# A change to a kernel

A Trainium2 kernel in raw Bass. Each change is traced through the code before it is run; then its result is given, and at the end why.

## The inputs

From the reference program:

~~~python
D_MODEL = 1024
BATCH = 1
SEQ = 256
DEPTH = 2
N_MIXERS = 2
N_RWKV_LAYERS = (DEPTH + 1) // 2
N_ATTN_LAYERS = DEPTH // 2
RMS_EPS = 1e-6
N_MOD = 6
RWKV_HEAD = 64
RWKV_HEADS = D_MODEL // RWKV_HEAD
D_DECAY_LORA = 64
D_AAA_LORA = 64
D_GATE_LORA = 128
RWKV_GN_EPS = 64e-5
N_DIRS = 2
N_SHIFT_MIX = 6
ATTN_GROUPS = ((128, 1), (512, 4), (2048, 16))
N_GROUPS = len(ATTN_GROUPS)
ATTN_HEADS = 8
ATTN_HEAD_DIM = D_MODEL // ATTN_HEADS
QKV_WIDTH = N_GROUPS * 3 * ATTN_HEADS * ATTN_HEAD_DIM
Q_BLOCK = 64
NEG_INF = -1e30
N_EXPERT_GROUPS = 4
EXPERTS_PER_GROUP = 8
TOP_K_INNER = 2
D_EXPERT = D_MODEL // 4
PLE_DIM = 256
HEAD_DIM = 64
DIFF_HEADS = 4
DSA_HEADS = 8
IDX_HEADS = 8
IDX_DIM = 64
TOPK_MAX = 256
N_GROUPS_2 = 4
TOP_K_IN_GROUP = 2
D_EXPERT_2 = 256
ROPE_THETA = 500000.0
ROT_DIM = HEAD_DIM // 4
Q_BLOCK_2 = 128
LN_EPS = 1e-5
NEG_INF_2 = -1e30
ALPHA = (2 * DEPTH) ** 0.25
BETA = (8 * DEPTH) ** -0.25
DIFF_WIDTH = DIFF_HEADS * 2 * HEAD_DIM
def setup_inputs(seed=0):
    out = dict(first_inputs(seed))
    for name, value in second_inputs(seed + 1).items():
        if name != "x":
            out[name + "_2"] = value
    return out
def setup_inputs(seed=0):
    import zlib
    import numpy as np
    out = dict(_drawn_inputs(seed))
    spreads = {}
    factors = {'norm_tm_g': 3.221,
     'rw_ln_w': 4.915,
     'rw_ln_b': 5.738,
     'moe_router_g_b': 4.126,
     'moe_router_e_b': 4.551,
     'diff_subln_g_2': 8.0,
     'ln1_g_2': 3.022,
     'ln1_b_2': 2.935,
     'b_route_group_2': 8.0,
     'b_route_expert_2': 6.328,
     'ln2_g_2': 3.303,
     'ln2_b_2': 3.112}
    for name, (base, spread) in spreads.items():
        noise = np.random.default_rng([zlib.crc32(name.encode()), seed]).standard_normal(out[name].shape)
        drawn = base * np.exp(spread * noise) if base else spread * noise
        out[name] = __import__('jax').numpy.asarray(drawn.astype(out[name].dtype))
    for name, factor in factors.items():
        out[name] = (out[name] * factor).astype(out[name].dtype)
    return out
~~~

## The kernel

This version passes the check below. Parts that the changes do not touch are left out, as marked.

~~~python
import math
from contextlib import ExitStack
import numpy as np
import concourse.bass as bass
from concourse import mybir
F32 = mybir.dt.float32
I32 = mybir.dt.int32
ALU = mybir.AluOpType
ACT = mybir.ActivationFunctionType
X = mybir.AxisListType.X
MUL, ADD, SUB, MAX = ALU.mult, ALU.add, ALU.subtract, ALU.max
P = 128
# ... lines 13 to 28 left out
GROUPS = ((128, 1), (512, 4), (2048, 16))
# ... lines 30 to 43 left out
ROT = 16
THETA = 500000.0
# ... lines 46 to 49 left out
        self.sem, self.base = sem, 0
# ... lines 51 to 56 left out
        self.sem, self.n = sem, 0
# ... lines 58 to 152 left out
def make_core(nc, ctx, a):
# ... lines 154 to 175 left out
    k.ps = ctx.enter_context(nc.psum_tensor("ps", [P, 8, HALF], F32))
# ... lines 177 to 184 left out
        Signal(sem(n)) for n in ("small_landed", "early_landed", "router_landed", "stored"))
# ... lines 186 to 189 left out
        Signal(sem(n)) for n in ("ada_read", "ada_made", "ada_moved", "ada_rows", "lora_landed", "norm_ready", "ada_landed"))
# ... lines 191 to 193 left out
        Signal(sem(name)) for name in (
            "columns_moved", "rotated", "turned_in", "features_moved", "index_made", "index_moved", "units_scored",
            "units_scaled", "units_exp", "units_mixed", "units_turned", "units_moved", "units_valued", "units_out",
            "branch_ready"))
# ... lines 198 to 204 left out
        Signal(sem(name)) for name in (
            "slots_built", "gated_built", "tokens_taken", "taken_by_scalar", "taken_by_vector", "turned", "hidden_moved",
            "gated_moved", "silu_ready", "hidden_ready", "out_half", "out_moved0", "out_moved1"))
    (k.route_logits, k.route_turned, k.route_ranks, k.route_steps, k.route_exp, k.route_rows, k.route_constants,
     k.embed_turned, k.embed_ready, k.gates_ready) = (
        Signal(sem(name)) for name in (
            "route_logits", "route_turned", "route_ranks", "route_steps", "route_exponents", "route_rows", "route_constants",
            "embed_turned", "embed_ready", "gates_ready"))
    k.over_landed = [sem(f"overflow_landed{i}") for i in range(2 * DEPTH)]
    k.over_turn = [sem(f"overflow_turn{i}") for i in range(2 * DEPTH)]
    (k.mix_products, k.job_made, k.job_moved, k.masked, k.prepared, k.gram_ready, k.inverse_ready,
     k.inverse_t_ready, k.x_ready, k.values_ready, k.solved_ready, k.state_ready, k.factors_ready, k.output_copied,
     k.sums_ready, k.exponents_ready) = (
        [Signal(sem(f"{name}{z}")) for z in range(2)] for name in (
            "mix_products", "job_made", "job_moved", "masked", "prepared", "gram_ready", "inverse_ready",
            "inverse_t_ready", "x_ready", "values_ready", "solved_ready", "state_ready", "factors_ready", "output_copied",
            "sums_ready", "exponents_ready"))
    (k.squares_ready, k.bonus_ready, k.variance_ready, k.roots_ready, k.output_ready) = (
        Signal(sem(name)) for name in ("squares_ready", "bonus_ready", "variance_ready", "roots_ready",
                                       "output_ready"))
# ... lines 225 to 297 left out
def bank(k, b, n=1):
# ... lines 299 to 408 left out
def opening_phase(k, b):
# ... lines 410 to 421 left out
    inv = (np.float32(1.0) / np.float32(THETA) ** (np.arange(0, ROT, 2, dtype=np.float32) / np.float32(ROT)))
# ... lines 423 to 434 left out
    with k.nc.Block() as block:
# ... lines 436 to 489 left out
        def _(vec):
# ... lines 491 to 493 left out
            for j in range(ROT // 2):
                k.vec_chain.mark(vec.memset(freq[:, j:j + 1], float(inv[j])))
# ... lines 496 to 589 left out
def to_features_phase(k, src, dst, rows, end, norm=None, loaded=0, first=None):
# ... lines 591 to 594 left out
    with k.nc.Block() as block:
# ... lines 596 to 599 left out
        def _(act):
# ... lines 601 to 604 left out
            for s in range(shared, rows):
                t = k.ps[:, s // 2, (s % 2) * T:(s % 2 + 1) * T]
                if norm is None:
                    k.act_chain.mark(act.activation(dst[:, s, :], t, ACT.Copy))
# ... lines 609 to 752 left out
def rwkv_project_phase(k, b):
# ... lines 754 to 759 left out
    with k.nc.Block() as block:
# ... lines 761 to 768 left out
        def _(act):
# ... lines 770 to 772 left out
            for j, dst in enumerate((b.rT, b.kT, b.v)):
# ... lines 774 to 777 left out
                act.activation(dst, bank(k, 4 * (j % 2), 4).rearrange("p (t d) -> p t d", t=dst.shape[1]),
                               ACT.Copy).then_inc(k.act_done.sem, 1)
            act.wait_ge(k.ada_made.sem, k.ada_made.at(4))
            act.activation(k.gate_row[:, :, :], v3(bank(k, 4, 4), 2, D), ACT.Copy).then_inc(k.ada_moved.sem, 1)
# ... lines 782 to 784 left out
            act.activation(b.ta, k.ps[:, 1, 0:T], ACT.Copy).then_inc(k.act_done.sem, 1)
# ... lines 786 to 906 left out
    k.ada_rows.close(1)
    k.ada_landed.close(64)
    k.act_done.close(6)
    k.vec_done.close(24)
    k.pe_done.close(5)
    for sig in (k.squares_ready, k.roots_ready):
        sig.close(1)
def rwkv_jobs():
    place, made, moved, settled, turn = {}, [0, 0], [0, 0], {}, 0
    for n in range(-1, NB + 1):
        order = []
        if n + 1 < NB:
            order += [(kind, z, n + 1, 2) for kind in ("decay", "rate") for z in range(2)]
        if 0 <= n < NB:
            order += [(kind, z, n, 1) for kind in ("at", "bt", "kt") for z in range(2)]
        if 0 <= n < NB:
            order.append(("bonus", 0, n, 1))
        if n > 0:
            order += [("gate", z, n - 1, 1) for z in range(2)]
        for kind, z, q, moves in order:
            d = turn % 2
            turn += 1
            before = moved[d]
            made[d] += 1
            moved[d] += moves
            place[kind, z, q] = (d, made[d], moved[d], before)
        settled[n] = tuple(moved)
    return place, made, settled
def rwkv_mix_phase(k, b):
    c = Carver(k.region, k.region_w, b.end)
    s = Carver(k.arena, SLOTS * SLOT, b.arena_at)
    w2, a2, g2, blk, stage, tri, id2, cols = b.w2, b.a2, b.g2, b.blk, b.stage, b.tri, b.id2, b.cols
    MC = 2 * CHUNKS
    per_set = lambda car, n: v3(car.take(2 * n), 2, n)
    arts = s.take(2 * 2 * 2 * 2 * T).rearrange("p (b z w t) -> p b z w t", b=2, z=2, w=2)
    lq = s.take(2 * 8 * 3 * CH).rearrange("p (z o w n) -> p z o w n", z=2, o=8, w=3)
    mk = s.take(2 * 8 * 2 * CH).rearrange("p (z o w n) -> p z o w n", z=2, o=8, w=2)
    aw = s.take(2 * 8 * 2 * CH).rearrange("p (z o w n) -> p z o w n", z=2, o=8, w=2)
    ktok = s.take(2 * 8 * CH).rearrange("p (z o n) -> p z o n", z=2, o=8)
    inv_x = s.take(2 * 2 * 8 * CH)
    inv, xb = (v.rearrange("p (z o n) -> p z o n", z=2, o=8) for v in (inv_x[:, 0:1024], inv_x[:, 1024:2048]))
    wg = inv_x.rearrange("p (z o w n) -> p z o w n", z=2, o=8, w=2)
    invT = s.take(2 * 8 * CH).rearrange("p (z o n) -> p z o n", z=2, o=8)
    eneg = per_set(s, 2 * T)
    btT, ktT = (c.take(2 * 2 * T).rearrange("p (z m t) -> p z m t", z=2, m=2) for _ in range(2))
    rrk = c.take(2 * T)
    sums = per_set(c, 2 * T)
    ein = c.take(2 * MC * (CH + 1)).rearrange("p (z o n) -> p z o n", z=2, o=MC)
    rate, kd, prod = (per_set(c, 2 * T) for _ in range(3))
    ysb = c.take(2 * TILES * FS)
    extra = c.take(2 * TILES * FS)
    st = c.take(2 * 3 * 2 * CH).rearrange("p (z i m n) -> p z i m n", z=2, i=3, m=2)
    pts = c.take(2 * 2 * MC).rearrange("p (b z o) -> p b z o", b=2, z=2)
    bonus = v3(c.take(3 * 16), 3, 16)
    var, mean = c.take(16), c.take(16)
    og = v3(k.xT[:, :, :].rearrange("p k t -> p (k t)"), TILES, D)
    n_small = 16 * len(b.later)
    out_of = lq[:, :, :, 0].rearrange("p z (c o) n -> p z c o n", c=2)
    phi = invT.rearrange("p z (c o) n -> p z c o n", c=2)
    half = lambda i: slice(i * CH, (i + 1) * CH)
    order = lambda z: range(CHUNKS) if z == 0 else range(CHUNKS - 1, -1, -1)
# ... lines 968 to 977 stand in the diff
        eng.wait_ge(sig.sem, sig.at(count))
    def job_made(eng, kind, z, n):
        d, made, _, _ = place[kind, z, n]
        reached(eng, k.job_made[d], made)
    def job_moved(eng, kind, z, n):
        d, _, moved, _ = place[kind, z, n]
        reached(eng, k.job_moved[d], moved)
    def job_bank(kind, z, n):
        return k.ps[:, 4 * place[kind, z, n][0] + 3, :]
    def move_done(kind, z, n):
        return k.job_moved[place[kind, z, n][0]].sem
    def masks(z):
        return tri[:, z].rearrange("p (a w) n -> p a (w n)", a=1).to_broadcast([P, 8, 2 * CH])
    def features(q):
        return slice(q * FS, (q + 1) * FS)
    def row(j, q):
        return b.ln[:, j:j + 1, features(q)].to_broadcast([P, 2 * TILES, FS])
    def per_head(ap):
        return ap.rearrange("p (h n) -> p h n", n=HN)
    def bc_head(ap, n):
        return ap.rearrange("p (h a) -> p h a", a=1).to_broadcast([P, n, HN])
    with k.nc.Block() as block:
        @block.sync
        def _(sp):
            for z in range(2):
                reached(sp, k.output_copied[z], 2 * NB)
                job_made(sp, "gate", z, NB - 1)
            n = k.starts["rwo"] + WHILE_FINISHING
            assert not {2, 3} & {at for at, _, _ in k.slots[k.starts["rwo"]:n]}
            issue(k, sp, n)
        @block.gpsimd
        def _(pool):
            link = lambda ins: k.pool_chain.link(pool, ins)
            link(pool.memset(ein[:, 0, :, 0:1], 1.0))
            link(pool.memset(ein[:, 1, :, CH:CH + 1], 1.0))
            pool.sem_inc(k.pool_done.sem, 1)
        @block.tensor
        def _(pe):
            def job_start(kind, z, n):
                d, _, _, before = place[kind, z, n]
                if before:
                    reached(pe, k.job_moved[d], before)
                return job_bank(kind, z, n)
            def job_end(mm, kind, z, n):
                mm.then_inc(k.job_made[place[kind, z, n][0]].sem, 1)
            def lora(kind, z, n):
                out = job_start(kind, z, n)
                w, t = (w2, b.tw) if kind == "decay" else (a2, b.ta)
                for m in range(2):
                    mm = pe.matmul(out[:, m * T:(m + 1) * T], w[half(z), (2 * n + m) * P:(2 * n + m + 1) * P], t[half(z), :],
                                   start=True, stop=True)
                job_end(mm, kind, z, n)
            def to_tokens(kind, z, n):
                out = job_start(kind, z, n)
                for m in range(2):
                    for tile in range(TILES):
                        if kind == "at":
                            src = arts[:, n % 2, z, 0, m * T + tile * P:m * T + (tile + 1) * P]
                        else:
                            src = (btT if kind == "bt" else ktT)[:, z, m, tile * P:(tile + 1) * P]
                        at_ = (m * TILES + tile) * P
# ... lines 1039 to 1046 left out
            def bonus_sums(n):
                out = job_start("bonus", 0, n)
                reached(pe, k.bonus_ready, n + 1)
# ... lines 1050 to 1069 left out
            def inverses(z, bank_, lhsT, rhs, first):
                for o in range(8):
                    for cp in range(2):
                        mm = pe.matmul(k.ps[half(cp), bank_, o * CH:(o + 1) * CH], lhsT(half(cp), o), rhs(half(cp), o),
                                       start=first and o == 0, stop=True, skip_group_check=True)
                done(mm, z)
            inv_ = lambda z: lambda h, o: inv[h, z, o]
            invT_ = lambda z: lambda h, o: invT[h, z, o]
            xb_ = lambda z: lambda h, o: xb[h, z, o]
            one_ = lambda h, o: id2[h, :]
            def x_products(z):
                for o in range(8):
                    for cp in range(2):
                        mm = pe.matmul(k.ps[half(cp), 4 * z + 2, o * CH:(o + 1) * CH], lq[half(cp), z, o, 0], inv[half(cp), z, o],
# ... lines 1084 to 1097 left out
            def solved(z):
                for o in range(8):
                    for cp in range(2):
                        at = (o % 4) * 2 * CH
                        mm = pe.matmul(k.ps[half(cp), 4 * z + o // 4, at:at + 2 * CH], invT[half(cp), z, o],
# ... lines 1103 to 1119 left out
                    for m in range(2):
                        for tile in range(TILES):
                            for cp, par in pair:
                                o = place_of(par, m, tile)
                                at = (m * TILES + tile) * 2 * CH
                                mm = pe.matmul(k.ps[half(par), 4 * z + cp, at:at + 2 * CH], wg[half(cp), z, o, 0],
                                               lq[half(cp), z, o, 1:3].rearrange("p w n -> p (w n)"), start=True, stop=True)
                done(mm, z)
            def hop(n, z, i):
                reached(pe, k.state_ready[z], 3 * n + i)
                ch = order(z)[i]
                tile, cp = ch // 2, ch % 2
                for m in range(2):
                    for par in range(2):
                        at = (m * TILES + tile) * CH
                        mm = pe.matmul(k.ps[half(par), 4 * z + 2 + cp, at:at + CH], phi[half(par), z, cp, m * TILES + tile],
                                       st[half(par), z, i - 1, m], start=False, stop=True, skip_group_check=True)
                done(mm, z)
            def outputs(n, z):
                reached(pe, k.factors_ready[z], 2 * (n + 1))
                for par in range(2):
                    for m in range(2):
                        for tile in range(TILES):
                            o = place_of(par, m, tile)
                            for term in range(2):
                                for cp in range(2):
                                    lhsT = mk[half(cp), z, o, 1] if term else lq[half(cp), z, o, 1]
                                    rhs = value(n, par, m, tile, cp) if term else wg[half(cp), z, o, 1]
                                    at = (m * TILES + tile) * CH
                                    mm = pe.matmul(k.ps[half(cp), 4 * z + par, at:at + CH], lhsT, rhs,
                                                   start=(m == 0 and tile == 0 and term == 0), stop=True, skip_group_check=True)
                done(mm, z)
            def state_outputs(n, z):
                reached(pe, k.state_ready[z], 3 * (n + 1))
                products(pe, z, n, Y)
                for i in range(1, CHUNKS):
                    ch = order(z)[i]
                    tile, cp = ch // 2, ch % 2
                    for m in range(2):
                        for par in range(2):
                            at = (m * TILES + tile) * CH
                            mm = pe.matmul(k.ps[half(cp), 4 * z + par, at:at + CH], out_of[half(par), z, cp, m * TILES + tile],
                                           st[half(par), z, i - 1, m], start=False, stop=True, skip_group_check=True)
                done(mm, z)
            pe.wait_ge(k.small_landed.sem, k.small_landed.at(n_small))
            for kind in ("decay", "rate"):
                for z in range(2):
                    lora(kind, z, 0)
            for d in range(2):
                reached(pe, k.job_moved[d], settled[-1][d])
            for n in range(NB):
                p, more = n + 1, n + 1 < NB
                for z in range(2):
                    reached(pe, k.prepared[z], n + 1)
                    if n:
                        reached(pe, k.output_copied[z], 2 * n)
                    grams(n, z, btT, (4 * z, 4 * z + 1))
                for z in range(2):
                    if n:
                        reached(pe, k.state_ready[z], 3 * n)
                    grams(n, z, ktT, (4 * z + 2, 4 * z + 3))
# ... lines 1181 to 1187 stand in the diff
                    lora("decay", 0, p)
                    lora("decay", 1, p)
                for i in range(1, 6):
                    for z in range(2):
                        reached(pe, k.inverse_ready[z], 5 * n + i)
                        x_products(z)
                        if i == 2:
                            to_tokens("at", z, n)
                        elif i == 3:
                            to_tokens("kt", z, n)
                    for z in range(2):
                        reached(pe, k.x_ready[z], 5 * n + i)
                        if i > 1:
# ... lines 1201 to 1207 stand in the diff
                        elif i == 2:
                            to_tokens("bt", z, n)
                        elif i == 3 and z == 0:
                            bonus_sums(n)
                        elif i == 4 and n:
                            gate(z, n - 1)
                for z in range(2):
                    mixed_values(n, z)
                for z in range(2):
                    reached(pe, k.inverse_t_ready[z], 5 * n + 5)
                    reached(pe, k.values_ready[z], n + 1)
                    job_moved(pe, "at", z, n)
                    solved(z)
                for z in range(2):
                    reached(pe, k.solved_ready[z], 2 * (n + 1))
                    job_moved(pe, "bt", z, n)
                    job_moved(pe, "kt", z, n)
                    reached(pe, k.job_moved[z], settled[n][z])
                    state_terms(n, z)
                for z in range(2):
                    state_factors(z)
                reached(pe, k.factors_ready[0], 2 * n + 1)
                hop(n, 0, 1)
                outputs(n, 0)
                reached(pe, k.factors_ready[1], 2 * n + 1)
                hop(n, 1, 1)
                hop(n, 0, 2)
                outputs(n, 1)
                hop(n, 1, 2)
                for z in range(2):
                    state_outputs(n, z)
            for z in range(2):
                gate(z, NB - 1)
        @block.scalar
        def _(act):
            def sigmoids(kind, z, n):
                job_made(act, kind, z, n)
                out, src, j = sums if kind == "decay" else rate, job_bank(kind, z, n), z if kind == "decay" else 2 + z
                for m in range(2):
                    act.activation(out[:, z, m * T:(m + 1) * T], src[:, m * T:(m + 1) * T], ACT.Sigmoid,
                                   bias=cols[:, j, 2 * n + m:2 * n + m + 1]).then_inc(move_done(kind, z, n), 1)
            def move_bonus(n):
                job_made(act, "bonus", 0, n)
                act.activation(bonus[:, n % 3], job_bank("bonus", 0, n)[:, 0:16], ACT.Copy).then_inc(move_done("bonus", 0, n), 1)
            def exponents(z, n):
                reached(act, k.sums_ready[z], n + 1)
                c3 = sums[:, z].rearrange("p (o n) -> p o n", n=CH)
                last = CH - 1 if z == 0 else 0
                act.activation(ein[:, z, :, 1 - z:1 - z + CH], c3, ACT.Exp, scale=-DECAY).then_inc(k.exponents_ready[z].sem, 1)
                act.activation(eneg[:, z], sums[:, z], ACT.Exp, scale=DECAY).then_inc(k.exponents_ready[z].sem, 1)
                act.activation(pts[:, n % 2, z], c3[:, :, last], ACT.Exp, scale=-DECAY).then_inc(k.exponents_ready[z].sem, 1)
            def move_tokens(kind, z, n):
                job_made(act, kind, z, n)
                dst = {"at": aw[:, z, :, 0], "bt": lq[:, z, :, 2], "kt": ktok[:, z]}[kind]
                act.activation(dst.rearrange("p (q o) n -> p q o n", q=2),
                               job_bank(kind, z, n).rearrange("p (o q n) -> p q o n", q=2, n=CH),
                               ACT.Copy).then_inc(move_done(kind, z, n), 1)
            def move_inverse(z, n, i):
                products(act, z, n, at_inv(i))
                act.activation(inv[:, z].rearrange("p o n -> p (o n)"), k.ps[:, 4 * z + 1, :],
                               ACT.Copy).then_inc(k.inverse_ready[z].sem, 1)
# ... lines 1269 to 1278 stand in the diff
            for z in range(2):
                exponents(z, 0)
            for n in range(NB):
                p, more = n + 1, n + 1 < NB
                for z in range(2):
                    move_inverse(z, n, 0)
                if more:
                    for z in range(2):
                        reached(act, k.prepared[z], n + 1)
                        sigmoids("decay", z, p)
                move_inverse(0, n, 1)
# ... lines 1290 to 1296 stand in the diff
                move_tokens("at", 1, n)
# ... lines 1298 to 1304 stand in the diff
                move_tokens("kt", 0, n)
# ... lines 1306 to 1321 stand in the diff
                for z in range(2):
                    products(act, z, n, W)
                    act.activation(wg[:, z, 4:8].rearrange("p o w n -> p (o w n)"), k.ps[:, 4 * z + 1, :],
                                   ACT.Copy).then_inc(k.solved_ready[z].sem, 1)
                for z in range(2):
                    products(act, z, n, LAST)
                    if n and z == 0:
                        reached(act, k.output_ready, n)
                    y = ysb.rearrange("p (z t m q n) -> p z q m t n", z=2, t=TILES, m=2, q=2)
                    for par in range(2):
                        act.activation(y[:, z, par], k.ps[:, 4 * z + par, 0:256].rearrange("p (m t n) -> p m t n", m=2, t=TILES),
                                       ACT.Copy).then_inc(k.output_copied[z].sem, 1)
            finish_roots(NB - 1)
        @block.vector
        def _(vec):
            link = lambda ins: k.vec_chain.link(vec, ins)
            mark = k.vec_chain.mark
            def settle():
                vec.wait_ge(k.vec_chain.sem, k.vec_chain.n)
            kT = lambda n: b.kT[:, 2 * n:2 * n + 2].rearrange("p m t -> p (m t)")
            rT = lambda n: b.rT[:, 2 * n:2 * n + 2].rearrange("p m t -> p (m t)")
            col = lambda j, n, m: cols[:, j, 2 * n + m:2 * n + m + 1]
            part = lambda m: slice(m * T, (m + 1) * T)
            kk = lambda n: b.kk[:, 2 * n:2 * n + 2].rearrange("p m t -> p (m t)")
            def add_up(n, z):
                job_moved(vec, "decay", z, n)
                v = sums[:, z, ::-1] if z else sums[:, z]
                vec.tensor_tensor_scan(v, b.seg, v, 0.0, MUL, ADD).then_inc(k.sums_ready[z].sem, 1)
            def new_keys(n, z):
                job_moved(vec, "rate", z, n)
                for m in range(2):
                    mark(vec.tensor_scalar(kd[:, z, part(m)], rate[:, z, part(m)], col(5, n, m), col(7, n, m), MUL, ADD))
                settle()
                mark(vec.tensor_tensor(kd[:, z], kd[:, z], kT(n), MUL))
                link(vec.tensor_tensor(rate[:, z], rate[:, z], kk(n), MUL))
            def bonus_terms(n):
                if n:
                    job_made(vec, "bonus", 0, n - 1)
                for m in range(2):
                    mark(vec.tensor_scalar(rrk[:, part(m)], rT(n)[:, part(m)], col(6, n, m), None, MUL))
                settle()
                mark(vec.tensor_tensor(prod[:, 0], rrk, kd[:, 0], MUL))
                link(vec.tensor_tensor(prod[:, 1], rrk, kd[:, 1], MUL))
                vec.sem_inc(k.bonus_ready.sem, 1)
            def left_sides(n, z):
                reached(vec, k.exponents_ready[z], 3 * (n + 1))
                three = lambda v: v.rearrange("p (o n) -> p o n", n=CH)
                mark(vec.scalar_tensor_tensor(out=three(arts[:, n % 2, z, 0]), in0=three(kk(n)), scalar=-1.0,
                                              in1=ein[:, z, :, z:z + CH], op0=MUL, op1=MUL))
                mark(vec.tensor_tensor(three(arts[:, n % 2, z, 1]), three(rT(n)), ein[:, z, :, 1 - z:1 - z + CH], MUL))
            def right_sides(n, z):
                if n:
                    job_made(vec, "bt", z, n - 1)
                    job_made(vec, "kt", z, n - 1)
                flat = lambda v: v[:, z].rearrange("p m t -> p (m t)")
                mark(vec.tensor_tensor(flat(btT), rate[:, z], eneg[:, z], MUL))
                mark(vec.tensor_tensor(flat(ktT), kd[:, z], eneg[:, z], MUL))
                settle()
                vec.sem_inc(k.prepared[z].sem, 1)
            def finish_means(n):
                for z in range(2):
                    reached(vec, k.output_copied[z], 2 * (n + 1))
                link(vec.tensor_reduce(mean, per_head(ysb), X, ADD))
                link(vec.tensor_scalar(mean, mean, 1.0 / HN, None, MUL))
                link(vec.tensor_tensor(per_head(ysb), per_head(ysb), bc_head(mean, 16), SUB))
            def finish_squares(n):
                link(vec.tensor_tensor(extra, ysb, ysb, MUL))
            def finish_variances(n):
                link(vec.tensor_reduce(var, per_head(extra), X, ADD))
                link(vec.tensor_scalar(var, var, 1.0 / HN, GN_EPS, MUL, ADD))
                vec.sem_inc(k.variance_ready.sem, 1)
            y4 = ysb.rearrange("p (t f) -> p t f", f=FS)
            yz = ysb.rearrange("p (z t f) -> p z t f", z=2, t=TILES)
            def finish_scale(n):
                reached(vec, k.roots_ready, n + 1)
                link(vec.reciprocal(var, var))
                link(vec.tensor_tensor(per_head(ysb), per_head(ysb), bc_head(var, 16), MUL))
            def finish_gain(n):
                link(vec.tensor_tensor(y4, y4, row(0, n), MUL))
            def finish_shift(n):
                link(vec.tensor_tensor(y4, y4, row(1, n), ADD))
            def finish_extra(n):
                job_moved(vec, "bonus", 0, n)
                for z in range(2):
                    mark(vec.tensor_tensor(extra.rearrange("p (z t h n) -> p z t h n", z=2, t=TILES, n=HN)[:, z],
                                           b.v[:, :, features(n)].rearrange("p t (h n) -> p t h n", n=HN),
                                           bonus[:, n % 3, 8 * z:8 * z + 8].rearrange("p (t h a) -> p t h a", t=TILES, a=1)
                                           .to_broadcast([P, TILES, 4, HN]), MUL))
                settle()
            def finish_sum(n):
                link(vec.tensor_tensor(ysb, ysb, extra, ADD))
            def finish_gates(n):
                for z in range(2):
                    job_made(vec, "gate", z, n)
                    vec.tensor_tensor(ysb[:, z * HALF:(z + 1) * HALF], ysb[:, z * HALF:(z + 1) * HALF], job_bank("gate", z, n),
                                      MUL).then_inc(move_done("gate", z, n), 1)
                for z in range(2):
                    job_moved(vec, "gate", z, n)
                link(vec.tensor_tensor(og[:, :, features(n)], yz[:, 0], yz[:, 1], ADD))
                vec.sem_inc(k.output_ready.sem, 1)
            def bc(ap, n):
                return ap.rearrange("p (a n) -> p a n", a=1).to_broadcast([P, n, CH])
            def move_grams(n, z):
                products(vec, z, n, FIRST)
                link(vec.tensor_tensor(lq[:, z, :, 0:2].rearrange("p o w n -> p o (w n)"),
                                       v3(bank(k, 4 * z, 2), 8, 2 * CH), masks(z), MUL))
                link(vec.tensor_tensor(invT[:, z], lq[:, z, :, 0], bc(stage[:, 1 - z, 0], 8), MUL))
                link(vec.tensor_tensor(invT[:, z], invT[:, z], bc(id2, 8), ADD))
                vec.sem_inc(k.gram_ready[z].sem, 1)
            def move_x(n, z, i):
                products(vec, z, n, at_x(i))
                vec.tensor_tensor(xb[:, z], v3(k.ps[:, 4 * z + 2, :], 8, CH), bc(stage[:, z, i], 8),
                                  MUL).then_inc(k.x_ready[z].sem, 1)
            def move_values(n, z):
# ... lines 1436 to 1444 stand in the diff
                tile, cp = ch // 2, ch % 2
                decay = pts[:, n % 2, z, ch:MC:CHUNKS].rearrange("p (m a) -> p m a", a=1).to_broadcast([P, 2, CH])
                new = k.ps[:, 4 * z + 2 + cp, 0:256].rearrange("p (m t n) -> p t m n", m=2, t=TILES)[:, tile]
                vec.tensor_tensor(st[:, z, i], new, decay, MUL).then_inc(k.state_ready[z].sem, 1)
            def move_factors(n, z):
                products(vec, z, n, G)
                both = k.ps[:, 4 * z:4 * z + 2, :].rearrange("p c (o w n) -> p c o w n", w=2, n=CH)
                one = id2.rearrange("p (c o n) -> p c o n", c=1, o=1).to_broadcast([P, 2, 4, CH])
                vec.tensor_tensor(phi[:, z], both[:, :, :, 1], one, ADD).then_inc(k.factors_ready[z].sem, 1)
                right = arts[:, n % 2, z, 1].rearrange("p (o c n) -> p c o n", c=2, n=CH)
                vec.tensor_tensor(out_of[:, z], both[:, :, :, 0], right, ADD).then_inc(k.factors_ready[z].sem, 1)
            vec.wait_ge(k.pool_done.sem, k.pool_done.at(1))
            for z in range(2):
                add_up(0, z)
            for z in range(2):
                new_keys(0, z)
            for z in range(2):
                left_sides(0, z)
                right_sides(0, z)
            bonus_terms(0)
            for n in range(NB):
                p, more = n + 1, n + 1 < NB
                for z in range(2):
                    move_grams(n, z)
                for z in range(2):
                    move_values(n, z)
                if n:
                    finish_means(n - 1)
                for i in range(1, 6):
                    for z in range(2):
                        move_x(n, z, i)
                    if n:
                        if i == 1:
                            finish_squares(n - 1)
                        elif i == 3:
                            finish_scale(n - 1)
                        elif i == 4:
                            finish_shift(n - 1)
                        elif i == 5:
# ... lines 1484 to 1490 stand in the diff
                        elif i == 3:
                            finish_gain(n - 1)
                        elif i == 4:
                            finish_extra(n - 1)
                        elif i == 5:
                            finish_gates(n - 1)
                    if more and i == 2:
                        add_up(p, 1)
                    elif more and i == 5:
                        new_keys(p, 0)
                for z in range(2):
                    products(vec, z, n, W)
                    vec.tensor_copy(wg[:, z, 0:4].rearrange("p o w n -> p (o w n)"), k.ps[:, 4 * z, :]).then_inc(k.solved_ready[z].sem, 1)
                if more:
                    new_keys(p, 1)
                for z in range(2):
                    move_state(n, z, 0)
                if more:
                    left_sides(p, 0)
                for z in range(2):
                    move_factors(n, z)
                if more:
                    left_sides(p, 1)
                for z in range(2):
                    move_state(n, z, 1)
                if more:
                    right_sides(p, 0)
                for z in range(2):
                    move_state(n, z, 2)
                if more:
                    right_sides(p, 1)
                    bonus_terms(p)
            n = NB - 1
            finish_means(n)
            finish_squares(n)
            finish_variances(n)
            finish_extra(n)
            finish_scale(n)
            finish_gain(n)
            finish_shift(n)
            finish_sum(n)
            finish_gates(n)
    k.small_landed.close(n_small)
    k.pool_done.close(1)
    for z in range(2):
        k.mix_products[z].close(NB * LAST)
        k.job_made[z].close(jobs_made[z])
        k.job_moved[z].close(settled[NB][z])
        for sig_, count in ((k.masked, 1), (k.prepared, 1), (k.gram_ready, 1), (k.inverse_ready, 5),
                            (k.inverse_t_ready, 5), (k.x_ready, 5), (k.values_ready, 1), (k.solved_ready, 2), (k.state_ready, 3),
                            (k.factors_ready, 2), (k.output_copied, 2), (k.sums_ready, 1), (k.exponents_ready, 3)):
            sig_[z].close(NB * count)
    for sig_ in (k.bonus_ready, k.variance_ready, k.roots_ready, k.output_ready):
        sig_.close(NB)
    return og
def router_loads(k, i):
    a = k.a
    NR = N_GROUPS + EXPERTS
    rw, rb = k.router[:, :, :], k.router_bias[:, :]
    small = []
    if i < DEPTH:
# ... lines 1552 to 1568 left out
def route_parts(k, i, logits_at, ranks_at):
# ... lines 1570 to 1579 left out
    before, ones, weigh = (c.take(P) for _ in range(3))
# ... lines 1581 to 1629 left out
    def copy_rows(act):
        for tile in range(TILES):
            k.act_chain.mark(act.activation(k.xm[:, tile], k.x[:, tile].rearrange("p (m s) -> p s m", s=K8), ACT.Copy))
        act.wait_ge(k.act_chain.sem, k.act_chain.n)
    def move_rows(act):
        act.wait_ge(k.route_turned.sem, k.route_turned.at(1))
        act.activation(k.xm.rearrange("p t s m -> p (t s m)"), bank(k, 4, 4), ACT.Copy).then_inc(k.route_rows.sem, 1)
# ... lines 1637 to 1681 left out
        link(vec.scalar_tensor_tensor(out=e2, in0=oh1, scalar=-BIG, in1=sel, op0=MUL, op1=ADD))
# ... lines 1683 to 1711 left out
        link(vec.scalar_tensor_tensor(out=above, in0=totals, scalar=float(WIDE), in1=order_, op0=MUL, op1=ADD))
# ... lines 1713 to 1722 left out
        link(vec.scalar_tensor_tensor(out=other, in0=other, scalar=float(CAP), in1=each(pick), op0=SUB, op1=MUL))
# ... lines 1724 to 1822 left out
def experts_phase(k, i, extra=None):
# ... lines 1824 to 1866 left out
    with k.nc.Block() as block:
# ... lines 1868 to 1984 left out
        def _(act):
# ... lines 1986 to 1988 left out
            def take_tokens(q):
                act.wait_ge(k.taken.sem, k.taken.at(2 * q + 1))
                act.activation(xe[:, q % 2, 0:4].rearrange("p s w n -> p (s w n)"), k.ps[:, 4, :], ACT.Copy).then_inc(k.taken_act.sem, 1)
            take_tokens(0)
            for q in range(ROUNDS):
# ... lines 1994 to 1997 left out
                if i >= DEPTH:
                    wait_pair(act, k.out_half, q)
                    act.activation(out[:, 0:HALF], k.ps[:, 4, :], ACT.Copy).then_inc(k.out_moved0.sem, 1)
# ... lines 2001 to 2062 left out
def moe_sums_phase(k):
    with k.nc.Block() as block:
# ... lines 2065 to 2068 left out
        def _(act):
            k.act_chain.link(act, act.activation(k.x[:, 1], bank(k, 2, 2), ACT.Copy))
def qkv_phase(k, b):
# ... lines 2072 to 2085 left out
    with k.nc.Block() as block:
# ... lines 2087 to 2158 left out
        def _(act):
            load_gate_bias(k, act, 1, gate_bias, k.lora_landed)
            for n, (g, j) in enumerate(jobs):
# ... lines 2162 to 2164 left out
                act.activation(dst, v3(src, dst.shape[1], dst.shape[2]), ACT.Copy,
# ... lines 2166 to 2174 left out
def dilated_phase(k, b):
    G = len(GROUPS)
    s = scratch(k)
    away = v3(s.take(G * (T + P)), G, T + P)
    sc = s.take(2 * TILES * G * T).rearrange("p (z t g n) -> p z t g n", z=2, t=TILES, g=G)
    pT = s.take(TILES * G * T).rearrange("p (g t n) -> p g t n", t=TILES, g=G)
    neg_max, den = (v3(s.take(AH * TILES), AH, TILES) for _ in range(2))
    slopes = [2.0 ** (-8.0 * (j + 1) / (G * AH)) for j in range(G * AH)]
# ... lines 2183 to 2186 left out
    with k.nc.Block() as block:
        @block.tensor
        def _(pe):
            def scores(h, tile):
                if h:
                    pe.wait_ge(k.scores_scaled[tile].sem, k.scores_scaled[tile].at(h))
                for g in range(G):
                    mm = pe.matmul(score(tile, g), b.q[:, g, h, tile * P:(tile + 1) * P], b.k[:, g, h], start=True, stop=True)
                mm.then_inc(k.scores_made[tile].sem, 1)
            def turned(h):
                for tile in range(TILES):
                    pe.wait_ge(k.scores_exp[tile].sem, k.scores_exp[tile].at(h + 1))
                    for g in range(G):
# ... lines 2200 to 2204 left out
            def values(h):
# ... lines 2206 to 2208 left out
                for tile in range(TILES):
                    for g in range(G):
                        for n in range(TILES):
                            mm = pe.matmul(k.ps[:, 4, tile * ADH:(tile + 1) * ADH], pT[:, g, tile, n * P:(n + 1) * P],
                                           b.v[:, g, n, h * ADH:(h + 1) * ADH], start=(g == 0 and n == 0),
                                           stop=(g == G - 1 and n == TILES - 1))
# ... lines 2215 to 2226 left out
        def _(act):
# ... lines 2228 to 2234 left out
            for h in range(AH):
                if h:
                    act.wait_ge(k.values_made.sem, k.values_made.at(h))
                for tile in range(TILES):
                    act.wait_ge(k.probs_turned[tile].sem, k.probs_turned[tile].at(h + 1))
                    k.act_chain.mark(act.activation(pT[:, 0:2, tile], v3(bank(k, 5 + tile), 2, T), ACT.Copy))
                k.act_chain.link(act, act.activation(pT[:, 2], v3(bank(k, 7), TILES, T), ACT.Copy))
# ... lines 2242 to 2245 left out
        def _(vec):
# ... lines 2247 to 2249 left out
            def scaled(h):
                for tile in range(TILES):
                    vec.wait_ge(k.scores_made[tile].sem, k.scores_made[tile].at(h + 1))
                    for g in range(G):
# ... lines 2254 to 2290 left out
def move_normed_act(k, act, n, bank0):
    act.wait_ge(k.columns_landed.sem, k.columns_landed.at(16 * n))
    act.wait_ge(k.pe_done.sem, k.pe_done.at(1))
    for s in range(K8 // 2, K8):
# ... lines 2295 to 2297 left out
        else:
            ins = act.activation(k.xT[:, s, :], t, ACT.Copy, scale=k.scale_col[:, 0, s:s + 1])
# ... lines 2300 to 2312 left out
def rms_rows_phase(k, gain):
# ... lines 2314 to 2316 left out
    with k.nc.Block() as block:
# ... lines 2318 to 2324 left out
        def _(act):
# ... lines 2326 to 2329 left out
            act.activation(k.x[:, 1], k.x[:, 1], ACT.Copy, scale=ss[:, 1:2]).then_inc(k.act_done.sem, 2)
# ... lines 2331 to 2348 left out
def layer_norm_phase(k, gain, bias, n_used, product=None, embed=None, at=0, features=False):
# ... lines 2350 to 2358 left out
    with k.nc.Block() as block:
# ... lines 2360 to 2369 left out
        def _(act):
# ... lines 2371 to 2381 left out
            link(act.activation(sq1, sums(1), ACT.Copy, accum_out=minus))
            link(act.activation(minus, minus, ACT.Copy, scale=-1.0 / D))
# ... lines 2384 to 2387 left out
            if plain:
                act.wait_ge(k.vec_done.sem, k.vec_done.at(3))
                act.activation(k.x[:, 1], k.x[:, 1], ACT.Copy, scale=var[:, 1:2]).then_inc(k.act_done.sem, 1)
# ... lines 2391 to 2453 left out
def second_front_phase(k, b, i):
# ... lines 2455 to 2461 left out
    START = (16, 18, 20, 22, 28, 31, 34, 37)
# ... lines 2463 to 2484 left out
    with k.nc.Block() as block:
# ... lines 2486 to 2497 left out
        def _(pe):
# ... lines 2499 to 2549 left out
            def unit_turn(u):
# ... lines 2551 to 2556 left out
                if START[u] + 2 > TURN_YA:
# ... lines 2558 to 2579 left out
            for q in range(QUARTERS):
# ... lines 2581 to 2600 left out
                for u in range(UNITS):
                    if q == START[u] + 3:
                        unit_values(u)
                    if q == START[u] + 2:
                        unit_turn(u)
                    if q == START[u]:
# ... lines 2607 to 2609 left out
        def _(act):
# ... lines 2611 to 2613 left out
            def columns_out(j):
                used_up(k, act, n0 + 4 + 2 * j)
                src = k.ps[:, 2 * (j % 2):2 * (j % 2) + 2, :]
                if j == 0:
                    k.act_chain.mark(act.activation(b.h[:, :, SEG["iq"]:SEG["iq"] + HALF], src, ACT.Copy))
                    n = SEG["ga"] - SEG["iq"] - HALF
                    k.act_chain.link(act, act.activation(b.h[:, :, SEG["iq"] + HALF:SEG["ga"]],
                                                         v3(k.ps[:, 4, 0:TILES * P], TILES, P)[:, :, 0:n], ACT.Copy))
# ... lines 2622 to 2624 left out
                if c0 < SEG["ga"]:
                    ins = act.activation(b.h[:, :, c0:c0 + HALF], src, ACT.Copy)
# ... lines 2627 to 2630 left out
            def features_out(count, bank0, slot0, slots):
                for g in range(0, slots, 2):
                    n = min(2, slots - g)
                    act.wait_ge(k.turned_in.sem, k.turned_in.at(count + g // 2 + 1))
                    act.activation(b.f[:, slot0 + g:slot0 + g + n], v3(k.ps[:, bank0 + g // 2, 0:n * T], n, T),
                                   ACT.Copy).then_inc(k.features_moved.sem, 1)
# ... lines 2637 to 2645 left out
            def unit_weights(u):
                act.wait_ge(k.units_turned.sem, k.units_turned.at(u + 1))
                n = 1 if u < DH else 2
                for tile in range(TILES):
                    k.act_chain.mark(act.activation(pT[:, tile, 0:n, 0:keys(tile)], weights(tile)[:, 0:n], ACT.Copy))
                act.wait_ge(k.act_chain.sem, k.act_chain.n)
                act.sem_inc(k.units_moved.sem, 1)
            for q in range(4, QUARTERS + 1):
# ... lines 2654 to 2674 left out
                for u in range(UNITS):
                    if q == START[u] + 2:
                        unit_weights(u)
                    if q == START[u] + 1:
# ... lines 2679 to 2682 left out
        def _(vec):
# ... lines 2684 to 2763 left out
            for q in range(4, QUARTERS):
# ... lines 2765 to 2802 left out
                for u in range(UNITS):
                    if q == START[u] + 3:
                        unit_out(u)
                    if q == START[u]:
                        unit_scaled(u)
                    if q == START[u] + 1:
# ... lines 2809 to 2836 left out
def second_layer_phases(k, i):
# ... lines 2838 to 2871 left out
    def load(act):
        act.dma_start(p_tok, a["p_2"][i, 0].rearrange("(t p) d -> p t d", p=P)).then_inc(k.early_landed.sem, 16)
        act.wait_ge(k.embed_turned.sem, k.embed_turned.at(1))
        act.activation(pT, v3(k.ps[:, 4, :], 2, T), ACT.Copy).then_inc(k.embed_ready.sem, 1)
    def move(act):
        used_up(k, act, p0 + 2)
        k.act_chain.link(act, act.activation(ple, v3(bank(k, 4, 4), TILES, D), ACT.Copy))
# ... lines 2879 to 2954 left out
~~~

## The check

Each version is built for the chip and then run in the instruction-level simulator with its race detector on. The run must end, and the outputs must be finite and agree with the reference within bounds. A version can fail by a data race, a semaphore race, a deadlock, NaN or inf, wrong values, a read of memory that it has not written, or a refusal by the build. The simulator fills memory that was never written with NaN and refuses most reads of bytes that still belong to an earlier tile.

## Change 1, to the kernel above

~~~diff
--- before.py
+++ after.py
@@ -968,10 +968,10 @@
     place, jobs_made, settled = rwkv_jobs()
     pairs = [[(0, 0), (1, 1)], [(0, 1), (1, 0)]]
     place_of = lambda par, m, tile: par * 4 + m * TILES + tile
-    FIRST, SECOND, START, X1, MV, W, Z, G, HOP1, Y, HOP2, LAST = 1, 2, 4, 5, 19, 20, 21, 22, 23, 24, 25, 26
-    at_x = lambda i: X1 + 3 * (i - 1)
-    at_inv = lambda i: START - 1 if i == 0 else at_x(i) + 1
-    at_invt = lambda i: at_x(i) + (2 if i < 5 else 1)
+    FIRST, SECOND, START, X1, MV, W, Z, G, HOP1, Y, HOP2, LAST = 1, 2, 3, 4, 14, 15, 16, 17, 18, 19, 20, 21
+    at_x = lambda i: X1 + 2 * (i - 1)
+    at_inv = lambda i: START if i == 0 else at_x(i) + 1
+    at_invt = at_x(5) + 1
     def products(eng, z, n, step):
         eng.wait_ge(k.mix_products[z].sem, k.mix_products[z].at(n * LAST + step))
     def reached(eng, sig, count):
@@ -1181,7 +1181,6 @@
                 for z in range(2):
                     reached(pe, k.gram_ready[z], n + 1)
                     inverses(z, 4 * z + 1, invT_(z), one_, True)
-                    inverses(z, 4 * z, one_, invT_(z), True)
                 for z in range(2):
                     reached(pe, k.masked[z], n + 1)
                 if more:
@@ -1201,7 +1200,8 @@
                             reached(pe, k.inverse_t_ready[z], 5 * n + i - 1)
                         if i < 5:
                             inverses(z, 4 * z + 1, invT_(z), xb_(z), False)
-                        inverses(z, 4 * z, xb_(z), invT_(z), False)
+                        else:
+                            inverses(z, 4 * z, xb_(z), invT_(z), True)
                         if i == 1 and more and z == 1:
                             lora("rate", 0, p)
                             lora("rate", 1, p)
@@ -1269,10 +1269,6 @@
             def finish_roots(n):
                 reached(act, k.variance_ready, n + 1)
                 act.activation(var, var, ACT.Sqrt).then_inc(k.roots_ready.sem, 1)
-            def move_inverse_t(n, i):
-                products(act, 1, n, at_invt(i))
-                act.activation(invT[:, 1].rearrange("p o n -> p (o n)"), k.ps[:, 4, :],
-                               ACT.Copy).then_inc(k.inverse_t_ready[1].sem, 1)
             for kind in ("decay", "rate"):
                 for z in range(2):
                     sigmoids(kind, z, 0)
@@ -1290,7 +1286,6 @@
                 if more:
                     sigmoids("rate", 0, p)
                 move_inverse(1, n, 1)
-                move_inverse_t(n, 1)
                 if more:
                     sigmoids("rate", 1, p)
                 move_tokens("at", 0, n)
@@ -1298,7 +1293,6 @@
                 move_inverse(0, n, 2)
                 move_tokens("bt", 0, n)
                 move_inverse(1, n, 2)
-                move_inverse_t(n, 2)
                 move_tokens("bt", 1, n)
                 if n:
                     finish_roots(n - 1)
@@ -1306,16 +1300,13 @@
                 move_tokens("kt", 1, n)
                 move_inverse(0, n, 3)
                 move_inverse(1, n, 3)
-                move_inverse_t(n, 3)
                 if more:
                     exponents(0, p)
                 move_bonus(n)
                 move_inverse(0, n, 4)
                 move_inverse(1, n, 4)
-                move_inverse_t(n, 4)
                 if more:
                     exponents(1, p)
-                move_inverse_t(n, 5)
                 for z in range(2):
                     products(act, z, n, MV)
                     act.activation(aw[:, z, :, 1], v3(k.ps[:, 4 * z + 2, :], 8, CH), ACT.Copy).then_inc(k.values_ready[z].sem, 1)
@@ -1436,9 +1427,14 @@
                 products(vec, z, n, SECOND)
                 vec.tensor_tensor(mk[:, z].rearrange("p o w n -> p o (w n)"), v3(bank(k, 4 * z + 2, 2), 8, 2 * CH), masks(z),
                                   MUL).then_inc(k.masked[z].sem, 1)
-            def move_inverse_t(n, i):
-                products(vec, 0, n, at_invt(i))
-                vec.tensor_copy(invT[:, 0].rearrange("p o n -> p (o n)"), k.ps[:, 0, :]).then_inc(k.inverse_t_ready[0].sem, 1)
+            def turn_inverse(n, z, i):
+                products(vec, z, n, at_inv(i))
+                vec.transpose(invT[:, z].rearrange("p o n -> p (o n)"), k.ps[:, 4 * z + 1, :]).then_inc(k.inverse_t_ready[z].sem, 1)
+            def end_inverse(n, z):
+                products(vec, z, n, at_invt)
+                reached(vec, k.inverse_t_ready[z], 5 * n + 4)
+                flat = invT[:, z].rearrange("p o n -> p (o n)")
+                vec.tensor_tensor(flat, flat, k.ps[:, 4 * z, :], ADD).then_inc(k.inverse_t_ready[z].sem, 1)
             def move_state(n, z, i):
                 products(vec, z, n, (Z, HOP1, HOP2)[i])
                 ch = order(z)[i]
@@ -1484,7 +1480,11 @@
                             finish_sum(n - 1)
                     if more and i == 2:
                         add_up(p, 0)
-                    move_inverse_t(n, i)
+                    for z in range(2):
+                        if i < 5:
+                            turn_inverse(n, z, i)
+                        else:
+                            end_inverse(n, z)
                     if n:
                         if i == 1:
                             finish_variances(n - 1)
~~~

### Trace

1. Hunks, in order.
   - Constants: `START` 4→3, `X1` 5→4, two products per stage, `LAST` 26→21. `at_invt` becomes a number.
   - PE opening: the product that put invT into bank 4z is gone.
   - PE stage loop: bank 4z is written only at i=5, with `first=True`.
   - ACT: `move_inverse_t` for z=1 and its five calls are gone.
   - DVE: `turn_inverse` reads bank 4z+1, writes `invT[:, z]`, and increments `inverse_t_ready[z]`. `end_inverse` adds bank 4z to `invT`.
   - DVE loop: both z are served at each i, four turns and one end.

2. Recount of `mix_products[z]` for one n.
   - Grams give 1 and 2, and the opening inverse gives 3 = START = at_inv(0).
   - Stage 1 gives x 4 and inverse 5. Stage 2 gives 6 and 7, stage 4 gives 10 and 11. Stage 5 gives x 12 and the bank-4z product 13 = at_x(5)+1.
   - mixed_values follows at 14, solved 15, state_terms 16, state_factors 17, hop 18, outputs 19, hop 20, state_outputs 21 = LAST.
   - Both z follow the order hop, outputs, hop. `close(NB * LAST)` agrees, with one `done` per helper as in the old constants (old MV 19 = 3+1+15). The counts close.

3. Ready counts. `inverse_ready[z]` gets i=0..4 from ACT, which is 5. `inverse_t_ready[z]` gets four turns and one end, also 5. At n=1, PE waits at i=2 for 6, which is turn 1, and `solved` waits for 10, which is the end. `end_inverse` waits for 5n+4, reached by its own engine's fourth turn. All increments of this semaphore now come from DVE for both z, so no two sources mix.

4. Is a DVE transpose enough for 64-wide matrices? The Trainium skill's VectorE page says that DVE transposes 32×32 blocks independently and not the whole array. The chunks are 64 wide: `half(i)` is i*CH with two halves of 128 partitions. A general 64×64 matrix would therefore come out wrong. The algebra limits what reaches the turn. `move_grams` starts from `lq * stage[.., 0]` plus identity, and `move_x` masks with `stage[:, z, i]` for i=1..5. Six stages doubling from 2×2 reach 64. After stages 0..4 the inverse is block diagonal with 32-wide blocks: 2, 4, 8, 16, 32. Its off-diagonal 32×32 blocks are zero, so an in-place transpose of each block is the full transpose. Only stage 5 couples the blocks, and there the code uses a matmul and not a turn. The contents of `stage` are left out; the doubling reading rests on the six masks, on `+ id2`, and on the `lq` in `x_products`, which carries no stage mask. The step closes on `if i < 5: turn_inverse`.

5. Stage 5 algebra. `inverses(z, 4 * z, xb_(z), invT_(z), True)` forms xb.T @ invT. With xb = masked(L·inv) this is (inv·L·inv) transposed. The old bank 4z held invT plus that same term, and the sum is now made in SBUF by `flat + ps`. `start=first and o == 0` holds for both cp. The halves lie in different quadrants, so each clears its own bits, and o=1..7 find clear bits and overwrite. This matches the bank rule of the PSUM page.

6. Operands. Transpose: PSUM F32 [128,512] to SBUF F32 [128,512], both dimensions multiples of 32. The add has one PSUM input and one SBUF input, so the limit of one PSUM tensor input is kept. Exact dtype limits of this DVE transpose are something the Trainium skill does not say; nothing printed refuses F32.

7. Overwrite order on `invT[:, z]`.
   - Turn i waits for at_inv(i), after PE's read of invT in that product.
   - PE's read at i+1 waits for `inverse_t_ready` 5n+i.
   - Turn 1 follows `move_grams`, whose writes are linked.
   - `end_inverse` waits for 5n+4 before its read (the read-after-write on DVE), and for product 13, PE's last read.
   - `solved` waits for 5n+5. `phi` is written later, after G.

8. Bank 4z+1 between PE and the readers. At i+1 PE writes after `inverse_t_ready` 5n+i (turn done). It also waits for `x_ready`, which descends from `x_products` behind `inverse_ready` 5n+i+1 (ACT copy done). `solved` writes banks 4z and 4z+1 after 5n+5, which covers both DVE reads. Bank 4z is last read by `move_grams`, ahead of `gram_ready`. No write overlaps a read.

9. Bank 4z+1 between ACT and DVE. For i=1..4 `move_inverse(z, n, i)` and `turn_inverse(n, z, i)` both wait for at_inv(i), and nothing orders one before the other. At n=0, z=0, i=1 both open at count 5 on bank 1, all quadrants. Both only read, so neither result depends on order and memory overlap is no race in the usual sense. The PSUM page, however, counts two reading engines on one bank and quadrant as a collision on silicon. The old code kept these reads apart, in banks 4z and 4z+1. The open question is whether the race detector treats a read pair as a bank conflict. The check's text names a bank conflict but does not say that it includes read against read.

10. Deadlock, since DVE now waits for the z=1 inverse products too. At i=2 `to_tokens("bt", 0, n)` stands before `inverses` for z=1 and needs at0 moved. ACT moves at0 before `move_inverse(0, n, 2)`, with no need of a DVE turn of stage 2. At i=3 `bonus_sums` needs kt0 moved, behind `finish_roots(n-1)`. That needs `variance_ready`, which DVE gives right after the stage-1 turns. At i=4 gate 0 needs kt1 moved, and gate 1 follows `inverses` for z=1; it needs the bonus move, behind `exponents(0, p)` and so behind `add_up(p, 0)`, which precedes the stage-2 turns. `exponents(1, p)` needs `add_up(p, 1)`, also at i=2. No cycle appears; the body of `gate` is left out.

11. Removed ACT waits. `sigmoids("rate", 1, p)` still follows `prepared` n+1 in the decay sigmoids, so old `rate` was read. `exponents(1, p)` is held by `sums_ready`. The MV copies wait for 14. The alias `wg` over `inv` and `xb` is written only after W, behind every PE read of either. No protection is lost.

12. Weighing. Counts, algebra, overwrite order and progress all close. The riskiest new data access is the DVE turn of `invT`, closed by `reached(pe, k.inverse_t_ready[z], 5 * n + i - 1)`, and its block limit by `if i < 5`. The remaining risk is step 9, a same-bank read pair that silicon would report and that a strict detector would flag as B. As a conflict of reads it changes no value in an ordinary race check. The forecast is a pass, with a data-race report as the main alternative.

Verdict before the run: it passes the check (chance of passing: 60 in 100).

### Result

The version failed with a data race.

~~~text
PsumBankConflict: PSUM bank conflict (core 0): Activation READ(ps) and the earlier DVE READ(ps) both use PSUM bank 1, partitions 0-31, and nothing orders them: the earlier instruction is DVE instruction #241 and engine Activation is only synchronized with DVE instructions through #239.
Prior Instruction I-4629 : DVE StreamTranspose wait:S[mix_products0]>=5 out=[dt.float32@store_set+22528:[[45792, 128], [1, 512]]] in=[dt.float32@ps_set+512:[[4096, 128], [1, 512]]]  update:S[inverse_t_ready0]++1
Current Instruction I-4306 : ACT Activation wait:S[mix_products0]>=5 out=[dt.float32@store_set+20480:[[45792, 128], [1, 512]]] in=[dt.float32@ps_set+512:[[4096, 128], [1, 512]], 0, 1, 0] func=ActivationFunctionType.Copy  update:S[inverse_ready0]++1
~~~

## Trying a fix

Step 9 found this pair: both instructions wait for `mix_products0` at 5 and read bank 1; #241 is the turn, I-4306 the copy that raises `inverse_ready0`. A repair can order them. Making `turn_inverse` wait for the copy's count, 5n+i+1, covers both z and stages 1 to 4.

~~~diff
--- before.py
+++ after.py
@@ -1430,4 +1430,5 @@
             def turn_inverse(n, z, i):
                 products(vec, z, n, at_inv(i))
+                reached(vec, k.inverse_ready[z], 5 * n + i + 1)
                 vec.transpose(invT[:, z].rearrange("p o n -> p (o n)"), k.ps[:, 4 * z + 1, :]).then_inc(k.inverse_t_ready[z].sem, 1)
             def end_inverse(n, z):
~~~

The copy of stage i raises `inverse_ready[z]` to 5n+i+1, so each turn now follows it. The next copy follows a product that waits for that turn. The new risk is a cycle: ACT reaches these copies behind token moves, roots, exponents and the bonus, all fed by PE work or DVE work ahead of the same stage's turns. None shows, though `gate` is partly unprinted. Wrong values from the block transpose could still have been hidden. Chance of passing: 85 in 100.

The patched version passed the check.

The pass shows that the added order ends the conflict and that the check finds no second fault; the patched version was not run on a chip. The body of `gate` is left out whole, not in part, so its share in the progress argument rests on the pass and not on printed lines. The patch cures the fault. The turn now waits for the ScalarE copy of its own stage, so it can no longer run beside that copy or ahead of it, and every transpose stays. The older wait on `at_inv(i)` is now implied. No other printed place needs the same mend.

## Why change 1 failed

The PSUM page of the Trainium skill decides the case: two different engines on one bank and 32-partition quadrant need an order, reads against reads included. The kernel before the change kept these readers apart: the copies of invT read bank 4z, those of inv bank 4z+1. On a chip the page measured the error on 20 of 20 executes for this pairing, with mostly wrong data for colliding readers.

The trace in hindsight. Step 9 found the exact pair, bank 1 at count 5 for z=0, and then dismissed it: "Both only read, so neither result depends on order". The same step cited the PSUM page, by which colliding readers get wrong data, so the result does depend on timing. Step 9 is also wrong that the check's text names a bank conflict: as printed it names a data race, and the result shows that the detector reports such a pair of reads under that heading. Two equal waits on one PE count, with no edge between ScalarE and VectorE, showed it before the run. Step 12 repeated the error by calling it a conflict that "changes no value".

Step 2 gives the old MV as "3+1+15" without naming the parts. The sum holds: 4 counts up to START, then 14 from the stages (3 each for four, 2 for the last), then 1. The new counts there are right too. Step 8's "No write overlaps a read" holds but leaves read pairs out. The block-size argument of step 4 and the progress argument of step 10 agree with the pass of the patched version, which keeps the transposes.

To carry over. When a change gives a second engine a read of a PSUM bank that another engine already reads, look for a wait that orders the two readers. Equal waits on the producer's count are not one, and reads by two different engines in one bank and quadrant conflict when nothing orders them.
